# A change to a kernel

A Trainium2 kernel in Tile. Each change is traced through the code before it is run; then its result is given, and at the end why.

## The inputs

From the reference program:

~~~python
D_MODEL = 1024
BATCH = 1
SEQ = 1024
DEPTH = 1
POOL_GROUPS = 4
POOL_WINDOWS = (2, 4, 8, 16)
POOL_GROUP_W = 128
POOL_W = POOL_GROUPS * POOL_GROUP_W
POOL_OUT_GROUP_W = D_MODEL // POOL_GROUPS
ATTN_HEADS = 16
HEAD_DIM = 64
ATTN_W = ATTN_HEADS * HEAD_DIM
Q_BLOCK = 128
N_BRANCH = 2
IN_W = POOL_W + 3 * ATTN_W + ATTN_HEADS + N_BRANCH * D_MODEL
PEER_HEADS = 8
N_KEYS = 128
N_EXPERTS = N_KEYS * N_KEYS
PEER_HALF = 128
PEER_KEY_DIM = 2 * PEER_HALF
PEER_TOPK = 16
TOK_CHUNK = 128
N_MOD = 6
EPS = 1e-6
NEG_INF = -1e30
kernel_name = "hybrid_pool_fox_peer_adaln_block"
_drawn_inputs = setup_inputs
def setup_inputs(seed: int = 0) -> dict:
    key = jax.random.key(seed)
    ks = jax.random.split(key, 20)
    nrm = jax.random.normal
    d = D_MODEL
    x = nrm(ks[0], (BATCH, SEQ, d), jnp.float32)
    c = nrm(ks[1], (BATCH, d), jnp.float32)
    w_mod = nrm(ks[2], (DEPTH, d, N_MOD * d), jnp.float32) * (0.5 * d ** -0.5)
    b_mod = nrm(ks[3], (DEPTH, N_MOD * d), jnp.float32) * 0.02
    norm1_g = 1.0 + 0.02 * nrm(ks[4], (DEPTH, d), jnp.float32)
    w_in = nrm(ks[5], (DEPTH, d, IN_W), jnp.float32) * d ** -0.5
    b_f = jax.random.uniform(ks[6], (DEPTH, ATTN_HEADS), jnp.float32, 1.0, 4.0)
    w_pool = nrm(ks[7], (DEPTH, POOL_GROUPS, POOL_GROUP_W, POOL_OUT_GROUP_W), jnp.float32) * POOL_GROUP_W ** -0.5
    pool_scale = 1.0 + 0.02 * nrm(ks[8], (DEPTH, d), jnp.float32)
    w_out = nrm(ks[9], (DEPTH, d, d), jnp.float32) * d ** -0.5
    norm2_g = 1.0 + 0.02 * nrm(ks[10], (DEPTH, d), jnp.float32)
    peer_w_query = nrm(ks[11], (DEPTH, d, PEER_HEADS * PEER_KEY_DIM), jnp.float32) * d ** -0.5
    peer_sub_keys = nrm(ks[12], (DEPTH, PEER_HEADS, 2, N_KEYS, PEER_HALF), jnp.float32) * PEER_HALF ** -0.5
    peer_u = nrm(ks[13], (DEPTH, N_EXPERTS, d), jnp.float32) * d ** -0.5
    peer_v = nrm(ks[14], (DEPTH, N_EXPERTS, d), jnp.float32) * PEER_HEADS ** -0.5
    final_g = 1.0 + 0.02 * nrm(ks[15], (d,), jnp.float32)
    return {"x": x, "c": c, "w_mod": w_mod, "b_mod": b_mod, "norm1_g": norm1_g,
            "w_in": w_in, "b_f": b_f, "w_pool": w_pool, "pool_scale": pool_scale,
            "w_out": w_out, "norm2_g": norm2_g, "peer_w_query": peer_w_query,
            "peer_sub_keys": peer_sub_keys, "peer_u": peer_u, "peer_v": peer_v,
            "final_g": final_g}
def setup_inputs(seed=0):
    import zlib
    import numpy as np
    out = dict(_drawn_inputs(seed))
    spreads = {}
    factors = {'norm1_g': 5.014, 'pool_scale': 19.243, 'norm2_g': 31.448, 'final_g': 7.76}
    for name, (base, spread) in spreads.items():
        noise = np.random.default_rng([zlib.crc32(name.encode()), seed]).standard_normal(out[name].shape)
        drawn = base * np.exp(spread * noise) if base else spread * noise
        out[name] = __import__('jax').numpy.asarray(drawn.astype(out[name].dtype))
    for name, factor in factors.items():
        out[name] = (out[name] * factor).astype(out[name].dtype)
    return out
~~~

## The kernel

This version passes the check below. Parts that the changes do not touch are left out, as marked.

~~~python
from contextlib import ExitStack
import concourse.bass as bass
import concourse.tile as tile
from concourse import mybir
from concourse._compat import with_exitstack
F = mybir.dt.float32
R = mybir.dt.float32r
BF = mybir.dt.bfloat16
I32 = mybir.dt.int32
U32 = mybir.dt.uint32
AF = mybir.ActivationFunctionType
OP = mybir.AluOpType
AX = mybir.AxisListType
S = 1024
D = 1024
NCH = 8
HEADS = 16
PH = 8
TOPK = 16
WINDOWS = (2, 4, 8, 16)
EPS = 1e-6
NEG = -1e30
PHASES = ((0, 512), (512, 256), (768, 256))
DT0, DT1 = 1, 6
ND = (DT1 - DT0) * 128
NH = ND // 2
NC16 = ND // 16
GBUFS = 3
GMORE = 2
GSTEP = 1.46
CHW = 3.0
GC = 0.9
GE = 1
WO = 0
XJ = 5
HP = 500
WX = (0, 0, 0)
RATES = (0.75, 0.6, 0.68, 0.7)
WL = ((0, 1), (0, 1), (0, 1))
C_U, C_Q, C_K, C_V, C_F, C_GA, C_GB = 0, 4, 12, 20, 28, 29, 37
@with_exitstack
def block_kernel(ctx: ExitStack, tc: tile.TileContext, I, out, dbg=None):
    nc = tc.nc
    PS = bass.MemoryType.PSUM
    cst = ctx.enter_context(tc.tile_pool(name="cst", bufs=1))
    dram = ctx.enter_context(tc.tile_pool(name="dram", bufs=1, space=bass.MemoryType.DRAM))
    psum = ctx.enter_context(tc.tile_pool(name="psum", bufs=1, space=PS))
    sel = ctx.enter_context(tc.tile_pool(name="sel", bufs=1))
    gp = ctx.enter_context(tc.tile_pool(name="gp", bufs=1))
    W = {"i": 0, "m": 0}
    bg = {"todo": [], "credit": 0.0, "rate": 1.0}
    def tick(us):
        bg["credit"] += us * bg["rate"]
        while bg["todo"] and bg["credit"] > 0:
            cost = next(bg["todo"][0], None)
            if cost is None:
                bg["todo"].pop(0)
            else:
                bg["credit"] -= cost
        bg["credit"] = min(bg["credit"], 0.0)
    def drain(n=0):
        while len(bg["todo"]) > n:
            for _ in bg["todo"][0]:
                pass
            bg["todo"].pop(0)
    def z_tile(name="z"):
        return psum.tile([128, 512], F, name=name, tag="z", bufs=2)
    bank = {"n": 0, "free": True}
    def g_tile(name="G"):
        return psum.tile([128, 512], F, name=name, tag="G", bufs=1)
    def s_tile(name="s"):
        bank["n"] += 1
        if bank["free"] and bank["n"] % 3 == 0:
            return g_tile(name)
        return psum.tile([128, 512], F, name=name, tag="s", bufs=2)
    def pt_tile(name="pt"):
        return psum.tile([128, 512], F, name=name, tag="pt", bufs=2)
    def o_tile(name="o"):
        return psum.tile([128, 512], F, name=name, tag="o", bufs=1)
    ones = cst.tile([128, 128], F, name="ones")
    nc.vector.memset(ones, 1.0)
    ident = cst.tile([128, 128], F, name="ident")
    nc.gpsimd.affine_select(ident, ones, pattern=[[-1, 128]], compare_op=OP.is_equal, fill=0.0,
                            base=0, channel_multiplier=1)
    identb = cst.tile([128, 128], BF, name="identb")
    nc.vector.tensor_copy(identb, ident)
    onef = cst.tile([128, 128], F, name="onef")
# ... lines 88 to 91 left out
    maskb = cst.tile([128, 128], BF, name="maskb")
    nc.vector.tensor_copy(maskb, ones)
    iota = cst.tile([128, 128], F, name="iota")
    nc.gpsimd.iota(iota, pattern=[[1, 128]], base=0, channel_multiplier=0,
                   allow_small_or_imprecise_dtypes=True)
    epsc = cst.tile([128, 1], F, name="epsc")
    nc.vector.memset(epsc, EPS)
    corr = cst.tile([128, 4, 16], F, name="corr")
# ... lines 100 to 103 left out
    g1c = cst.tile([128, 8], F, name="g1c")
    g2c = cst.tile([128, 8], F, name="g2c")
    psc = cst.tile([128, 8], F, name="psc")
    bfc = cst.tile([16, 1], F, name="bfc")
    bm = cst.tile([128, 48], F, name="bm")
    modc = cst.tile([128, 48], F, name="modc")
    mts = cst.tile([48, 128], F, name="mts")
    uhist = cst.tile([128, 4, 16], F, name="uhist")
    nc.vector.memset(uhist, 0.0)
    flast = cst.tile([16, 1], F, name="flast")
# ... lines 114 to 116 left out
    modr = dram.tile([48, 128], F, name="modr")
    Fd = dram.tile([16, 2, S], F, name="Fd")
    kdh, kdl, vdh, vdl = {}, {}, {}, {}
    x1d = [dram.tile([128, D], F, name=f"x1d{t}") for t in range(8)]
    h2d = [dram.tile([128, D], F, name=f"h2d{t}") for t in range(8)]
    x1dT = dram.tile([128, 8, ND], F, name="x1dT")
    h2dT = [dram.tile([128, 8, ND], F, name=f"h2dT{x}") for x in range(2)]
    Gd = dram.tile([16, 128, NC16, 128], F, name="Gd")
# ... lines 125 to 128 left out
    rs8 = cst.tile([128, 8], F, name="rs8")
    def mod_cols(cb, lo, hi, bias=True):
        for i in range(lo, hi):
            wm = gp.tile([128, D], F, name="wm", tag="g", bufs=GBUFS)
            d = nc.sync.dma_start(wm, I["w_mod"][i * 128:(i + 1) * 128, :])
            if lo >= 16:
                tc.keep_in_program_order(d)
            nc.vector.scalar_tensor_tensor(wm, wm, 1.0, cb, op0=OP.mult, op1=OP.mult,
                                           accum_out=modc[:, i:i + 1])
        if bias:
            nc.vector.tensor_add(modc[:, lo:hi], modc[:, lo:hi], bm[:, lo:hi])
    def mod_first(cb):
        m2 = modc[:, 0:16].rearrange("p (a k) -> p k a", a=2)
        b2 = bm[:, 0:16].rearrange("p (a k) -> p k a", a=2)
        for k in range(8):
            mod_cols(cb, k, k + 1, False)
            mod_cols(cb, 8 + k, 9 + k, False)
            nc.vector.tensor_add(m2[:, k], m2[:, k], b2[:, k])
            nc.vector.scalar_tensor_tensor(sc1[:, k:k + 1], sc1[:, k:k + 1], 1.0, g1c[:, k:k + 1],
                                           op0=OP.add, op1=OP.mult)
    def rstd_rest():
        t1 = PHASES[1][0] // 128
        ss = cst.tile([128, 8 - t1], F, name="ssr")
        for i in range(t1, 8):
            xt = gp.tile([128, D], F, name="wm", tag="g", bufs=GBUFS)
            nc.sync.dma_start(xt, I["x"][i * 128:(i + 1) * 128, :])
            nc.scalar.activation(xt, xt, AF.Square, accum_out=ss[:, i - t1:i - t1 + 1])
            yield 1.0
        nc.scalar.activation(ss, ss, AF.Sqrt, scale=1.0 / D, bias=epsc)
        nc.vector.reciprocal(rs8[:, t1:8], ss)
    def mod_rest(cb):
        nc.sync.dma_start(g2c, I["norm2_g"])
        for i in range(16, 48):
            yield 2.0
            mod_cols(cb, i, i + 1)
        nc.vector.scalar_tensor_tensor(sc2, sc2, 1.0, g2c, op0=OP.add, op1=OP.mult)
    def mod_rows():
        mt = pt_tile("mt")
        nc.tensor.transpose(mt[:48, :128], modc, ident)
        nc.scalar.activation(mts, mt[:48, :128], AF.Copy)
        nc.sync.dma_start(modr, mts)
    def mod_row(i):
        return modr[8 * i:8 * i + 8, :].rearrange("a b -> (a b)").partition_broadcast(128)
    def rms(src, kind):
        ss = cst.tile([128, 4], F, name="ss", tag="ss" + kind, bufs=2)
        for h in range(2):
            junk = s_tile("junk")
            nc.scalar.activation(junk, src[:, h * 512:h * 512 + 512], AF.Square, accum_out=ss[:, h:h + 1])
        return rstd(ss)
    def rstd(ss):
        nc.vector.tensor_add(ss[:, 2:3], ss[:, 0:1], ss[:, 1:2])
        nc.scalar.activation(ss[:, 3:4], ss[:, 2:3], AF.Sqrt, scale=1.0 / D, bias=epsc)
        nc.vector.reciprocal(ss[:, 3:4], ss[:, 3:4])
        return ss[:, 3:4]
    def mv(dst, src):
        fix = lambda a: a.bitcast(F) if a.dtype == R else a
        return nc.sync.dma_start(fix(dst), fix(src))
    def split(hi, lo, src, eng_lo):
        nc.scalar.activation(hi, src, AF.Copy)
        eng_lo.tensor_tensor(lo, src, hi.bitcast(F), op=OP.subtract)
    wcount = [0, (1, 1)]
    def wl_eng():
        wcount[0] += 1
        on_dve, per = wcount[1]
        return nc.vector if wcount[0] % per < on_dve else nc.gpsimd
    def load_w(src, eng=None):
        wr = W["p"].tile([128, 8, 128], F, name="wr", tag="wr", bufs=2)
        nc.sync.dma_start(wr, src)
        W["i"] = (W["i"] + 1) % (W["n"] + W["m"])
        wp, n = (W["p"], W["n"]) if W["i"] < W["n"] else (W["x"], W["m"])
        wh = wp.tile([128, 8, 128], R, name="wh", tag="wh", bufs=n)
        wl = wp.tile([128, 8, 128], R, name="wl", tag="wl", bufs=n)
        split(wh, wl, wr, eng or wl_eng())
        return wh, wl
    def w_row(name):
        return W["p"].tile([128, 8, 128], F, name=name, tag="wr", bufs=2).rearrange("p a b -> p (a b)")
    def mm3(ps, ah, al, bh, bl, start, stop):
        nc.tensor.matmul(ps, ah, bh, start=start, stop=False)
        nc.tensor.matmul(ps, ah, bl, start=False, stop=False)
        nc.tensor.matmul(ps, al, bh, start=False, stop=stop)
    class Ph:
        pass
    def tpool(name, side):
        return tc.alloc_tile_pool(name=name, bufs=1, side=side, reuse_waits="tile")
    def head(p):
# ... lines 214 to 217 left out
        c.KL = c.t0 + c.n
        c.near = "right" if p % 2 == 0 else "left"
        c.far = "left" if p % 2 == 0 else "right"
        c.big = tpool(f"big{p}", c.near)
        c.pooled, c.res = {}, {}
        n = c.n
        def tile_(tag, bufs=1, dt=F, w=None):
            if tag == "full" and w is None:
                return tile_(tag, bufs, dt, n + 16)[:, :n]
            return c.big.tile([128, w or n], dt, name=tag, tag=tag, bufs=bufs)
        def p_tile(name):
            return c.big.tile([128, D], F, name=name, tag="P", bufs=4 if n == 256 else 6)
        c.tile, c.p_tile = tile_, p_tile
        c.xs = W["xs"] if p else x_rows(c)
        return c
    def cols(tile_, n):
        v = tile_.rearrange("p (k t) -> p k t", t=n)
        return v, [v[:, k] for k in range(D // n)]
    def load_cols(p, row):
        t0, n = PHASES[p]
        per = D // n
        tiles, xs = [], []
        for b in range(8 // per):
            v, ks = cols(row(), n)
            nc.sync.dma_start(v, I["xt"][:, b * per:(b + 1) * per, t0:t0 + n])
            tiles.append(v)
            xs += ks
        return tiles, xs
    def rstd_T(c, ss):
        rs = c.tile("sc", 1)
        nc.scalar.activation(rs, ss, AF.Sqrt, scale=1.0 / D, bias=epsc)
        nc.vector.reciprocal(rs, rs)
        return rs
    def spread(c, rs):
        NQ = rs.shape[1]
        dg = c.tile("full", 3, w=c.n + 16)[:, :NQ * 128]
        for i in range(NQ):
            nc.vector.tensor_scalar(dg[:, i * 128:(i + 1) * 128], ident, rs[:, i:i + 1], None, op0=OP.mult)
        pt = pt_tile()[:, :NQ * 128]
        nc.tensor.matmul(pt, onef, dg, start=True, stop=True)
        return pt
    def x_rows(c):
        xs = []
        for i in range(c.NQ):
            xt = c.p_tile("xt")
            nc.sync.dma_start(xt, I["x"][i * 128:(i + 1) * 128, :])
            nc.vector.tensor_scalar(xt, xt, rms(xt, "a"), None, op0=OP.mult)
            xs.append(xt)
        return xs
    def x_cols(p, c):
        t0, n = PHASES[p]
        tiles, xs = load_cols(p, lambda: W["xq"].tile([128, D], F, name="xq", tag="xq", bufs=2))
        pt = spread(c, rs8[:, t0 // 128:(t0 + n) // 128])
        rsb = c.tile("full", 3, w=c.n + 16)[:, :n]
        nc.scalar.activation(rsb, pt, AF.Copy)
        for v in tiles:
            nc.vector.tensor_tensor(v, v, rsb[:, None, :].to_broadcast([128, D // n, n]), op=OP.mult)
        return xs
    def to_T(c, xs, rsb, sc, sh, th, tl, srcs):
        ws = [load_w(src) for src in srcs]
        zs = [(z_tile() if i < 2 else s_tile("z"))[:, :c.n] for i in range(len(srcs))]
        def mm(k):
            for z, (wh, wl) in zip(zs, ws):
                mm3(z, wh[:, k], wl[:, k], th[:, k], tl[:, k], k == 0, k == 7)
        for k in range(8):
            full = c.tile("full", 3)
            if len(xs) < 8:
                src = pt_tile()[:, :c.n]
                for i in range(c.NQ):
                    nc.tensor.transpose(src[:, i * 128:(i + 1) * 128], xs[i][:, k * 128:(k + 1) * 128], ident)
            elif rsb is None:
                src = xs[k]
            else:
                src = full
                nc.vector.tensor_tensor(full, xs[k], rsb, op=OP.mult)
# ... lines 293 to 299 left out
    def head2(c):
        n, t0 = c.n, c.t0
        c.hTh = c.big.tile([128, 8, n], R, name="hTh", tag="A")
        c.hTl = c.big.tile([128, 8, n], R, name="hTl", tag="B")
        cols = (C_F,) + ((C_U, C_GA, C_GB, C_Q) if c.p == 0 else ())
        zs = to_T(c, c.xs, None, sc1, sh1, c.hTh, c.hTl, [I["w_in"][i] for i in cols])
        z = zs[0]
        c.pre = dict(zip(cols[1:], zs[1:]))
        zf, e1 = (c.tile("full", 3)[:16] for _ in range(2))
# ... lines 309 to 316 left out
        fhl = c.big.tile([48, n], R, name="fhl", tag="fhl", bufs=1)
# ... lines 318 to 323 left out
    def proj(c, src, xh, xl):
        wh, wl = load_w(src)
        z = z_tile()[:, :c.n]
        for k in range(8):
            mm3(z, wh[:, k], wl[:, k], xh[:, k], xl[:, k], k == 0, k == 7)
        tick(24 * c.n * 0.00043)
        return z
    def w_in(c, i):
        return c.pre.pop(i) if i in c.pre else proj(c, I["w_in"][i], c.hTh, c.hTl)
    def u_unit(c, j):
        g, n = j // 2, c.n
# ... lines 335 to 343 left out
        while step < w:
            nx = c.tile("full", 3, w=n + 16)
# ... lines 346 to 350 left out
        pl = c.tile("full", 3)
        nc.vector.scalar_tensor_tensor(pl, cur[:, 16:], 1.0 / w, u[:, 16:], op0=OP.mult, op1=OP.subtract)
        ph = c.tile("plh", 1, R)
        plo = c.tile("pll", 1, R)
# ... lines 355 to 357 left out
        wh = c.big.tile([128, 256], R, name="wph", tag="wph", bufs=1)
        wl = c.big.tile([128, 256], R, name="wpl", tag="wpl", bufs=1)
        split(wh, wl, wr, nc.gpsimd)
        c.pooled[g] = (ph, plo, wh, wl)
    def g_unit(c, j):
        n = c.n
        z = w_in(c, C_GA + j)
        sA = c.tile("sA", 2)
        nc.scalar.activation(sA, z, AF.Tanh, scale=0.5)
        z2 = w_in(c, C_GB + j)
        sB = c.tile("sB", 2)
        nc.scalar.activation(sB, z2, AF.Tanh, scale=0.5)
        c.res[j] = (sA, sB)
        if not (c.p == 0 and j == 0):
            p_unit(c, j)
    def p_unit(c, j):
        sA, sB = c.res[j]
        n = c.n
        ph, plo, wh, wl = c.pooled[j // 2]
        E = slice((j % 2) * 128, (j % 2) * 128 + 128)
        z3 = z_tile()[:, :n]
        mm3(z3, wh[:, E], wl[:, E], ph, plo, True, True)
        nc.vector.scalar_tensor_tensor(sA, sA, 1.0, z3, op0=OP.add, op1=OP.mult)
    def phase(c, nxt):
# ... lines 382 to 388 left out
        def m_tile(tag, bufs=1, dt=F):
            return kq.tile([128, n], dt, name=tag, tag=tag, bufs=bufs)
        KS1, KS2, QS1, QS2 = {}, {}, {}, {}
        for a in range(2):
            lo = slice(64, 128) if a == 0 else slice(0, 64)
            KS1[a] = kq.tile([128, KL], R, name=f"ks1_{a}")
            KS2[a] = kq.tile([128, KL], R, name=f"ks2_{a}")
            nc.gpsimd.memset(KS2[a][lo].bitcast(F), 0.0)
            for s in range(2):
                QS1[s, a] = kq.tile([128, n], R, name=f"qs1_{s}{a}")
                QS2[s, a] = kq.tile([128, n], R, name=f"qs2_{s}{a}")
                nc.gpsimd.memset(QS2[s, a][lo].bitcast(F), 1.0)
        VH = kq.tile([128, KL // 128, 128], R, name="vh")
        VL = kq.tile([128, KL // 128, 128], R, name="vl")
        yd = [[dram.tile([128, n], F, name=f"yd{p}_{j}_{x}") for x in range(2)] for j in range(8)]
        def q_unit(j):
            s = j % 2
            z = w_in(c, C_Q + j)
            for a in range(2):
                H = slice(a * 64, a * 64 + 64)
                L = slice(64 - a * 64, 128 - a * 64)
                nc.scalar.activation(QS1[s, a][H], z[H], AF.Copy, scale=0.125)
                nc.scalar.activation(QS2[s, a][H], z[H], AF.Copy, scale=0.125)
                nc.vector.scalar_tensor_tensor(QS1[s, a][L], z[H], 0.125, QS1[s, a][H].bitcast(F),
                                               op0=OP.mult, op1=OP.subtract)
        def k_unit(j):
            z = w_in(c, C_K + j)
            T = slice(t0, t0 + n)
            for a in range(2):
                H = slice(a * 64, a * 64 + 64)
                L = slice(64 - a * 64, 128 - a * 64)
# ... lines 420 to 424 left out
                if not last:
                    kh = dram.tile([64, n], F, name=f"kdh{p}_{j}{a}")
                    kl = dram.tile([64, n], F, name=f"kdl{p}_{j}{a}")
# ... lines 428 to 430 left out
                for pp, (pt0, pn) in enumerate(PHASES[:p]):
                    TT = slice(pt0, pt0 + pn)
# ... lines 433 to 435 left out
        def v_unit(j):
            z = w_in(c, C_V + j)
            vt = c.tile("full", 3)
            nc.scalar.activation(vt, z, AF.Copy)
            pv = pt_tile()[:, :n]
            for i in range(NQ):
                nc.tensor.transpose(pv[:, i * 128:(i + 1) * 128], vt[:, i * 128:(i + 1) * 128], ident)
            B = slice(qb0, qb0 + NQ)
            pv3 = pv.rearrange("p (k e) -> p k e", k=NQ)
            split(VH[:, B], VL[:, B], pv3, nc.vector)
            if not last:
                vh = dram.tile([128, NQ, 128], F, name=f"vdh{p}_{j}")
                vl = dram.tile([128, NQ, 128], F, name=f"vdl{p}_{j}")
# ... lines 449 to 451 left out
            for pp, (pt0, pn) in enumerate(PHASES[:p]):
                BB = slice(pt0 // 128, (pt0 + pn) // 128)
                mv(VH[:, BB], vdh[pp, j])
                mv(VL[:, BB], vdl[pp, j])
        def att_units(j):
# ... lines 457 to 459 left out
            dn = mi.tile([128, NQ, 2, 2], F, name="dn", tag="dn", bufs=2)
            units = []
            def s_part(a, q, Pt):
                i = qb0 + q
                Lk = (i + 1) * 128
                Q = slice(q * 128, q * 128 + 128)
                parts = [(c, min(c + 512, Lk)) for c in range(0, Lk, 512)]
                mx = mi.tile([128, 2], F, name="mx", tag="mx", bufs=4)
                tiles = []
                for x, (c0, c1) in enumerate(parts):
                    sp = s_tile()
                    w = c1 - c0
                    dg = c1 == Lk
# ... lines 473 to 480 left out
                for x, ((c0, c1), sp) in enumerate(zip(parts, tiles)):
                    nc.scalar.activation(Pt[:, c0:c1], sp[:, :c1 - c0], AF.Exp, bias=mx[:, 0:1],
                                         accum_out=dn[:, q, a, x:x + 1])
                if len(parts) == 2:
                    nc.vector.tensor_add(dn[:, q, a, 0:1], dn[:, q, a, 0:1], dn[:, q, a, 1:2])
            def r_unit(pi):
                Qs = slice(2 * pi, 2 * pi + 2)
                rr = dn[:, Qs, :, 1]
                nc.vector.reciprocal(rr, dn[:, Qs, :, 0])
                re = mi.tile([128, 2, 2, 64], F, name="re", tag="re", bufs=1)
                nc.scalar.activation(re, rr[:, :, :, None].to_broadcast([128, 2, 2, 64]), AF.Copy)
                pr = pt_tile()
                for b in range(2):
                    nc.tensor.matmul(pr[:, b * 128:b * 128 + 128], re[:, b].rearrange("p a e -> p (a e)"), ident,
                                     start=True, stop=True)
                nc.scalar.activation(rb[:, pi * 256:pi * 256 + 256], pr[:, :256], AF.Copy, scale=0.5)
            def s_unit(a, pi, Ps):
                for b in range(2):
                    Pt = p_tile("P")
                    s_part(a, 2 * pi + b, Pt)
                    Ps.append(Pt)
                    tick(0.11 * (qb0 + 2 * pi + b + 1))
            def o_unit(a, pi, Ps):
                i1 = qb0 + 2 * pi + 1
                H = slice(a * 64, a * 64 + 64)
                o = o_tile()
                for kg in range(0, i1 + 1, 2):
                    pt = pt_tile()
                    lastg = kg + 1 == i1
                    for c in range(2):
                        kb = kg + c
                        K = slice(kb * 128, kb * 128 + 128)
                        off = c * 256
                        if kb < i1:
                            nc.tensor.transpose(pt[:, off:off + 128], Ps[0][:, K], ident)
                            off += 128
                        nc.tensor.transpose(pt[:, off:off + 128], Ps[1][:, K], ident)
                    w = 384 if lastg else 512
                    th = mi.tile([128, 512], R, name="th", tag="th", bufs=2)
                    tl = mi.tile([128, 512], R, name="tl", tag="tl", bufs=2)
                    split(th[:, :w], tl[:, :w], pt[:, :w], nc.vector)
                    for c in range(2):
                        kb = kg + c
                        w0 = 128 if kb == i1 else 256
                        T = slice(c * 256, c * 256 + w0)
                        mm3(o[:, 256 - w0:256], VH[:, kb], VL[:, kb], th[:, T], tl[:, T], kb == 0, kb == i1)
                tick(0.55 * (i1 + 1))
                C = slice(pi * 256, pi * 256 + 256)
                nc.vector.tensor_tensor(num[H, C], o[H, :256], rb[H, C], op=OP.mult)
            def fin():
# ... lines 531 to 533 left out
                if j == 7:
                    split(c.yh[:, j], c.yl[:, j], num, nc.vector)
                else:
                    yh = m_tile("yh", 1, R)
                    yl = m_tile("yl", 1, R)
# ... lines 539 to 543 left out
            PS_ = {}
            def su(a, pi):
                PS_[a, pi] = []
                units.append(lambda: s_unit(a, pi, PS_[a, pi]))
            def ou(a, pi):
                units.append(lambda: o_unit(a, pi, PS_[a, pi]))
# ... lines 550 to 565 left out
        for j in range(8):
            if j == XJ and p < 2:
                W["xs"] = x_cols(p + 1, c)
            au, fin = att_units(j)
            fill = [] if j < (GE if p else 1) else [lambda: u_unit(c, j), lambda: g_unit(c, j)]
            if j < 7:
                fill.append(lambda: q_unit(j + 1))
# ... lines 573 to 577 left out
            if j == 7:
                c.yh = big.tile([128, 8, n], R, name="yTh", tag="A")
                c.yl = big.tile([128, 8, n], R, name="yTl", tag="B")
# ... lines 581 to 589 left out
        if p == 2:
# ... lines 591 to 593 left out
            W["h2"] = [hx.tile([128, 8, ND], R, name=f"h2x{x}", tag=f"h2x{x}") for x in range(2)]
        nc_ = nxt()
        tiles, x1 = load_cols(p, lambda: p_tile("x1"))
        ss = o_tile()[:, :n]
        sa = c.tile("sc", 1)
        for e in range(8):
# ... lines 600 to 603 left out
            if e == 0:
                nc.scalar.activation(sa, x1[e], AF.Square)
                continue
            sq = c.tile("full", 3)
            nc.scalar.activation(sq, x1[e], AF.Square)
            if e < 7:
                nc.vector.tensor_tensor(sa, sa, sq, op=OP.add)
            else:
                nc.tensor.matmul(ss, onef, sa, start=True, stop=False)
                nc.tensor.matmul(ss, onef, sq, start=False, stop=True)
        if nc_:
            u_unit(nc_, 0)
            for g in range(GE):
                g_unit(nc_, g)
        rsb = rstd_T(c, ss)
        h2h = big.tile([128, 8, n], R, name="h2h", tag="A")
        h2l = big.tile([128, 8, n], R, name="h2l", tag="B")
# ... lines 621 to 623 left out
        if dl:
            T = slice(dl[0] * 128, dl[-1] * 128 + 128)
# ... lines 626 to 631 left out
        if gl:
            rows = [p_tile("row") for _ in gl]
            rs = {}
            for i, row in zip(gl, rows):
                for hf in range(2):
                    pt = pt_tile()
                    for k in range(4):
                        nc.tensor.transpose(pt[:, k * 128:(k + 1) * 128],
                                            x1[hf * 4 + k][:, i * 128:(i + 1) * 128], ident)
                    nc.scalar.activation(row[:, hf * 512:hf * 512 + 512], pt, AF.Copy)
                nc.sync.dma_start(x1d[qb0 + i], row)
                rs[i] = rms(row, "a")
            s2r, sh2r = p_tile("s2r"), p_tile("sh2r")
            nc.sync.dma_start(s2r, mod_row(4))
            nc.sync.dma_start(sh2r, mod_row(3))
            for i, row in zip(gl, rows):
                nc.vector.scalar_tensor_tensor(row, row, rs[i], s2r, op0=OP.mult, op1=OP.mult)
                nc.gpsimd.tensor_tensor(row, row, sh2r, op=OP.add)
                nc.sync.dma_start(h2d[qb0 + i], row)
        tv = [sel.tile([128, PH, 2, 16], F, name="mv", tag="mv", bufs=4) for _ in range(NQ)]
        tx = [sel.tile([128, PH, 2, 16], U32, name="mxi", tag="mxi", bufs=4) for _ in range(NQ)]
        for ch in range(16):
            h, half = ch // 2, ch % 2
            z = proj(c, I["w_query"][ch], h2h, h2l) if ch else z0
            if p == 2 and ch % 2:
                for x in range(2):
                    tc.keep_in_program_order(mv(W["h2"][x][:, ch // 2], h2dT[x][:, ch // 2]))
            q2 = c.tile("full", 3)
            nc.scalar.activation(q2, z, AF.Copy)
            ky = big.tile([128, 128], F, name="ky", tag="ky", bufs=2)
            nc.sync.dma_start(ky, I["keys"][ch])
            ps = pt_tile()[:, :n]
            for i in range(NQ):
                nc.tensor.matmul(ps[:, i * 128:(i + 1) * 128], q2[:, i * 128:(i + 1) * 128], ky,
                                 start=True, stop=True)
            sc = big.tile([128, n], F, name="sc", tag="sc", bufs=1)
            nc.scalar.activation(sc, ps, AF.Copy)
            for i in range(NQ):
                s_ = sc[:, i * 128:(i + 1) * 128]
                m_, x_ = tv[i][:, h, half], tx[i][:, h, half]
                tmp = sel.tile([128, 128], F, name="tmp", tag="tmp", bufs=2)
# ... lines 673 to 679 left out
    def choose(tt, mv_, mx_):
        yield 0.0
        dense = DT0 <= tt < DT1
        buf = sel.tile([128, 1024], F, name="cand", tag="cand", bufs=1)
        cand = buf[:, :PH * 96].rearrange("p (h x) -> p h x", h=PH)
        oh = buf.rearrange("p (h k x) -> p h k x", h=PH, k=16)
        pk = sel.tile([128, 896], F, name="pk", tag="pk", bufs=1)
# ... lines 687 to 693 left out
        ts = sel.tile([128, PH, 16], F, name="ts", tag="ts", bufs=1)
        ti = sel.tile([128, PH, 16], U32, name="ti", tag="ti", bufs=1)
        for h in range(PH):
            tmp = sel.tile([128, 128], F, name="tmp", tag="tmp", bufs=2)[:, :96]
# ... lines 698 to 706 left out
        u0 = sel.tile([128, 128], U32, name="u0", tag="u0", bufs=1)
# ... lines 708 to 712 left out
        nc.vector.scalar_tensor_tensor(ra, w0, -2.0, ra, op0=OP.add, op1=OP.max)
        nc.vector.tensor_scalar(u0, tif, 2, None, op0=OP.logical_shift_right)
        nc.vector.tensor_copy(w0, u0)
        nc.vector.scalar_tensor_tensor(ra, w0, -8.0, ra, op0=OP.add, op1=OP.max)
        nc.vector.scalar_tensor_tensor(rb, ra, -16.0, pf, op0=OP.mult, op1=OP.add)
        nc.vector.scalar_tensor_tensor(w0, ra, -8.0, pf, op0=OP.mult, op1=OP.add)
        nc.vector.scalar_tensor_tensor(rb, w0, -16.0, rb, op0=OP.add, op1=OP.max)
        nc.vector.scalar_tensor_tensor(w0, ra, -4.0, pf, op0=OP.mult, op1=OP.add)
        nc.vector.scalar_tensor_tensor(rb, w0, -32.0, rb, op0=OP.add, op1=OP.max)
        mxf = pk[:, 640:896].rearrange("p (h a k) -> p h a k", h=PH, a=2)
        nc.vector.tensor_copy(mxf, mx_)
        for half, r, dst in ((0, ra, w0), (1, rb, w1)):
            r4 = r.rearrange("p (h k) -> p h k", k=16)
            for part, to in ((0, dst), (1, pf)):
                for x in range(8):
                    v = mxf[:, :, half, part * 8 + x:part * 8 + x + 1].to_broadcast([128, PH, 16])
                    nc.vector.scalar_tensor_tensor(oh[:, :, :, x], r4, float(part * 8 + x), v,
                                                   op0=OP.is_equal, op1=OP.mult)
                    if x % 4 == 3:
                        yield 0.8
                nc.vector.tensor_reduce(to, oh.rearrange("p h k x -> p (h k) x"), axis=AX.X, op=OP.add)
                yield 1.1
            nc.vector.tensor_add(dst, dst, pf)
        gt = sel.tile([128, PH, 16], F, name="gate", tag="gated" if dense else f"gate{tt}", bufs=1)
        nc.vector.tensor_tensor(gt, ts, ts[:, :, 0:1].to_broadcast([128, PH, 16]), op=OP.subtract)
        nc.scalar.activation(gt, gt, AF.Exp)
        dn = sel.tile([128, PH], F, name="dn", tag="dn", bufs=1)
        nc.vector.tensor_reduce(dn, gt, axis=AX.X, op=OP.add)
        nc.vector.reciprocal(dn, dn)
        nc.vector.tensor_tensor(gt, gt, dn[:, :, None].to_broadcast([128, PH, 16]), op=OP.mult)
        gf = gt.rearrange("p h k -> p (h k)")
        if not dense or (dbg and "idx" in dbg):
            ix = sel.tile([128, 128], I32, name=f"idx{tt}")
            nc.vector.scalar_tensor_tensor(ix, w0, 128.0, w1, op0=OP.mult, op1=OP.add)
            idx[tt] = ix
            gate[tt] = gf
        yield CHW
        if dense:
            tr = W["gb"].tile([128, 3, 128], F, name="pairT", tag="pairT", bufs=DT1 - DT0)
            pt = pt_tile()
            for x, src in enumerate((w0, w1, gf)):
                nc.tensor.transpose(pt[:, x * 128:(x + 1) * 128], src, ident)
            nc.scalar.activation(tr, pt[:, :384].rearrange("p (a b) -> p a b", a=3), AF.Copy)
            pairT[tt] = tr
        if dbg and "idx" in dbg:
            nc.sync.dma_start(dbg["idx"][tt * 128:(tt + 1) * 128], ix)
            nc.sync.dma_start(dbg["gate"][tt * 128:(tt + 1) * 128], gate[tt])
    X = {"i": 0, "p": None}
    def g_row(name):
        X["i"] = (X["i"] + 1) % (GBUFS + (GMORE if X["p"] else 0))
        if X["i"] < GBUFS:
            return gp.tile([128, D], F, name=name, tag="g", bufs=GBUFS)
        return X["p"].tile([128, D], F, name=name, tag="g", bufs=GMORE)
    def gather(table, col):
        g = g_row("g")
        d = nc.gpsimd.indirect_dma_start(out=g, out_offset=None, in_=table,
                                         in_offset=bass.IndirectOffsetOnAxis(ap=col, axis=0))
        tc.keep_in_program_order(d)
        return g
    def experts(tt):
        h2 = gp.tile([128, D], F, name="h2", tag="ha", bufs=1)
        nc.sync.dma_start(h2, h2d[tt])
        dots = gp.tile([128, 128], F, name="dots", tag="dots", bufs=1)
        for k in range(128):
            yield GSTEP
            g = gather(I["peer_u"], idx[tt][:, k:k + 1])
            nc.vector.scalar_tensor_tensor(g, g, 1.0, h2, op0=OP.mult, op1=OP.mult, accum_out=dots[:, k:k + 1])
        nc.scalar.activation(dots, dots, AF.Gelu)
        nc.vector.tensor_mul(dots, dots, gate[tt])
        acc = gp.tile([128, D], F, name="acc", tag="ha", bufs=1)
        for k in range(128):
            yield GSTEP
            g = gather(I["peer_v"], idx[tt][:, k:k + 1])
            if k == 0:
                nc.vector.tensor_scalar(acc, g, dots[:, 0:1], None, op0=OP.mult)
            else:
                nc.vector.scalar_tensor_tensor(acc, g, dots[:, k:k + 1], acc, op0=OP.mult, op1=OP.add)
        yield GSTEP
        r0 = g_row("r0")
        nc.sync.dma_start(r0, mod_row(5))
        nc.vector.tensor_tensor(acc, acc, r0, op=OP.mult)
        r1, r2 = g_row("r1"), g_row("r2")
        nc.sync.dma_start(r1, x1d[tt])
        nc.sync.dma_start(r2, I["final_g"].partition_broadcast(128))
        finish(tt, acc, r1, r2, "g")
    def finish(tt, acc, r1, r2, kind):
        nc.vector.tensor_tensor(acc, acc, r1, op=OP.add)
        rs = rms(acc, kind)
        nc.vector.scalar_tensor_tensor(acc, acc, rs, r2, op0=OP.mult, op1=OP.mult)
        nc.sync.dma_start(out[tt * 128:(tt + 1) * 128, :], acc)
    def gates(gb, tt):
        Gb = {}
        tr = pairT[tt]
        dg = gb.tile([128, 2, 128], F, name="dg", tag="dg", bufs=1)
        du = gb.tile([128, 128], I32, name="du", tag="du", bufs=1)
        nc.vector.tensor_copy(du, tr[:, 1])
        nc.vector.tensor_scalar(du, du, 4, None, op0=OP.logical_shift_right)
        nc.vector.tensor_copy(dg[:, 0], du)
        nc.vector.scalar_tensor_tensor(dg[:, 1], dg[:, 0], -16.0, tr[:, 1], op0=OP.mult, op1=OP.add)
        def digits(c):
            T = slice(c * 16, c * 16 + 16)
            hi = gb.tile([128, 16, 8], F, name="hi", tag="hi", bufs=2)
            lo = gb.tile([128, 16, 16], F, name="lo", tag="lo", bufs=2)
            for o, d, n in ((hi, 0, 8), (lo, 1, 16)):
                nc.vector.tensor_tensor(o, iota[:, None, :n].to_broadcast([128, 16, n]),
                                        dg[:, d, T][:, :, None].to_broadcast([128, 16, n]), op=OP.is_equal)
            nc.gpsimd.tensor_tensor(hi, hi, tr[:, 2, T][:, :, None].to_broadcast([128, 16, 8]), op=OP.mult)
            return hi, lo
        def prep(q):
            if q % 4 == 0:
                Gb["d"] = digits(q // 4)
            hi, lo = Gb["d"]
            T = slice(q * 4, q * 4 + 4)
            X = slice(q % 4 * 4, q % 4 * 4 + 4)
            o1 = gb.tile([128, 4, 128], F, name="o1", tag="o1", bufs=3)
            o2 = gb.tile([128, 4, 8, 16], F, name="o2", tag="o2", bufs=3)
            nc.gpsimd.tensor_tensor(o2, hi[:, X, :, None].to_broadcast([128, 4, 8, 16]),
                                    lo[:, X, None, :].to_broadcast([128, 4, 8, 16]), op=OP.mult)
            nc.vector.tensor_tensor(o1, iota[:, None, :].to_broadcast([128, 4, 128]),
                                    tr[:, 0, T][:, :, None].to_broadcast([128, 4, 128]), op=OP.is_equal)
            return o1, o2.rearrange("p t a b -> p t (a b)")
        def use(q, o1, o2):
            c, r = divmod(q, 4)
            if r == 0:
                Gb[0] = gb.tile([128, 16, 8, 16], F, name="Gb", tag="Gb", bufs=2)
            ps = g_tile()
            for b in range(4):
                nc.tensor.matmul(ps[:, b * 128:(b + 1) * 128], o1[:, b], o2[:, b], start=True, stop=True)
            nc.scalar.activation(Gb[0][:, :, :, 4 * r:4 * r + 4].rearrange("p g i t -> p t (g i)"),
                                 ps.rearrange("p (t i) -> p t i", t=4), AF.Copy)
            if r == 3:
                nc.sync.dma_start(Gd[:, :, (tt - DT0) * 8 + c, :].rearrange("g p x -> p g x"),
                                  Gb[0].rearrange("p g i t -> p g (i t)"))
        last = None
        for q in range(32):
            yield GC
            cur = prep(q)
            if last:
                yield 0.1
                use(q - 1, *last)
            last = cur
        use(31, *last)
    def dense_experts():
        h2h, h2l = W["h2"]
        wcount[1] = (0, 1)
        dd = tpool("dd", "right")
        W["x"], W["m"], W["i"] = dd, 1, 2
        X["p"] = dd
        acc = dd.tile([128, 8, ND], F, name="accT")
        A = {}
        def up(e):
            if e % 8 == 0:
                A["G"] = dd.tile([128, NC16, 8, 16], F, name="Gg", tag="Gg", bufs=1)
                nc.sync.dma_start(A["G"], Gd[e // 8].rearrange("p c (i t) -> p c i t", i=8))
            wh, wl = load_w(I["ut"][e])
            G = A["G"][:, :, e % 8, :]
            A[e] = []
            for h in range(2):
                z = (z_tile() if h == 0 else pt_tile())[:, :NH]
                T = slice(h * NH, h * NH + NH)
                for k in range(8):
                    mm3(z, wh[:, k], wl[:, k], h2h[:, k, T], h2l[:, k, T], k == 0, k == 7)
                ge = dd.tile([128, NH], F, name="ge", tag="ge", bufs=3)
                ah = dd.tile([128, NH], R, name="ah", tag="ah", bufs=16)
                al = dd.tile([128, NH], R, name="al", tag="al", bufs=16)
                nc.scalar.activation(ge, z, AF.Gelu)
                ge3 = ge.rearrange("p (c t) -> p c t", t=16)
                nc.vector.tensor_tensor(ge3, ge3, G[:, h * NC16 // 2:(h + 1) * NC16 // 2], op=OP.mult)
                split(ah, al, ge, nc.vector)
                A[e].append((ah, al))
                tick(12 * ND * 0.00043)
        def down(gr, c):
            wh, wl = load_w(I["vt"][gr * 8 + c], nc.vector if c % 4 else nc.gpsimd)
            for h in range(2):
                o = s_tile("oT")[:, :NH]
                T = slice(h * NH, h * NH + NH)
                for i in range(8):
                    ah, al = A[gr * 8 + i][h]
                    mm3(o, wh[:, i], wl[:, i], ah, al, i == 0, i == 7)
                if gr == 0:
                    nc.vector.tensor_copy(acc[:, c, T], o)
                else:
                    nc.vector.tensor_tensor(acc[:, c, T], acc[:, c, T], o, op=OP.add)
                if gr == 15:
                    nc.vector.scalar_tensor_tensor(acc[:, c, T], acc[:, c, T], gt2[:, c:c + 1], A["x1"][:, c, T],
                                                   op0=OP.mult, op1=OP.add)
            tick(24 * ND * 0.00043)
        for gr in range(16):
            for i in range(8):
                up(gr * 8 + i)
            if gr == 15:
                A["x1"] = W["hx"].tile([128, 8, ND], F, name="h2x0", tag="h2x0")
                fg = W["hx"].tile([128, ND // 128, D], F, name="h2x1", tag="h2x1")
                nc.sync.dma_start(A["x1"], x1dT)
                nc.sync.dma_start(fg[:, 0], I["final_g"].partition_broadcast(128))
            for i in range(8):
                down(gr, i)
        rows = A["G"].rearrange("p a b c -> p (a b c)")
        for i in range(DT1 - DT0):
            tt = DT0 + i
            ps = [pt_tile() if i % 2 == 0 else z_tile() for _ in range(2)]
            ss = cst.tile([128, 4], F, name="ss", tag="ssd", bufs=2)
            for hf, pt in enumerate(ps):
                for c in range(4):
                    nc.tensor.transpose(pt[:, c * 128:(c + 1) * 128],
                                        acc[:, hf * 4 + c, i * 128:(i + 1) * 128], ident)
                nc.scalar.activation(s_tile("junk"), pt, AF.Square, accum_out=ss[:, hf:hf + 1])
            rs = rstd(ss)
            yt = rows[:, i * D:i * D + D]
            for hf, pt in enumerate(ps):
                H = slice(hf * 512, hf * 512 + 512)
                nc.vector.scalar_tensor_tensor(yt[:, H], pt, rs, fg[:, 0, H], op0=OP.mult, op1=OP.mult)
            nc.sync.dma_start(out[tt * 128:(tt + 1) * 128, :], yt)
        W["m"], X["p"] = 0, None
        drain()
        dd.release()
    W["p"], W["n"] = tpool("wp", "right"), 2
    cb = gp.tile([128, D], F, name="cb", tag="ha", bufs=1)
    nc.sync.dma_start(cb, I["c"].partition_broadcast(128))
    c = head(0)
    mod_first(cb)
    nc.sync.dma_start(bfc, I["b_f"])
    nc.sync.dma_start(psc, I["pool_scale"])
    nc.vector.tensor_scalar(psc, psc, 0.5, None, op0=OP.mult)
    W["x"] = tpool("w0", "left")
    W["m"] = 3
    head2(c)
    W["m"] = 0
    W["x"].release()
    u_unit(c, 0)
    g_unit(c, 0)
    bg["todo"] += [rstd_rest(), mod_rest(cb)]
    def next_head(p):
        def f():
            if p == 1:
                drain()
                mod_rows()
            return head(p)
        return f
    W["xq"] = tpool("xq", "left")
    c, ch = phase(c, next_head(1))
    gb = W["gb"] = tpool("gb", "right")
    bank["free"] = False
    late = [experts(tt) for tt in range(DT0)]
    bg["todo"] = ch[:DT0] + [f for i in range(DT0, 4) for f in (ch[i], gates(gb, i))]
    bg["rate"] = RATES[0]
    c, ch = phase(c, next_head(2))
    W["xq"].release()
    bg["todo"] += [f for i in range(4, DT1) for f in (ch[i - 4], gates(gb, i))][:-1] + late
    bg["rate"] = RATES[1]
    c, ch = phase(c, lambda: None)
    rest_ = late if late[0] in bg["todo"] else []
    bg["todo"] = [f for f in bg["todo"] if f not in late]
    drain()
    gb.release()
    bank["free"] = True
    bg["todo"] = ch + rest_ + [experts(tt) for tt in range(DT1, 8)]
    bg["rate"] = RATES[2]
    dense_experts()
    W["hx"].release()
    W["p"].release()
_OUT = (1, 1024, 1024)
def _layout(inputs):
    import numpy as np
    g = {k: np.asarray(v) for k, v in inputs.items()}
    def col(a):
        return np.ascontiguousarray(a.reshape(-1, 128).T)
    def chunks(w):
        return np.ascontiguousarray(w.reshape(8, 128, -1, 128).transpose(2, 1, 0, 3))
    w = g["w_in"][0]
    o_f = 512 + 3 * 1024
    w_in = np.concatenate([chunks(w[:, :o_f]), chunks(w[:, o_f:o_f + 128]), chunks(w[:, o_f + 16:])])
    return {
        "xt": np.ascontiguousarray(g["x"][0].T.reshape(8, 128, 1024).transpose(1, 0, 2)),
        "x": np.ascontiguousarray(g["x"][0]),
        "c": np.ascontiguousarray(g["c"][0]),
        "w_mod": np.ascontiguousarray(g["w_mod"][0].T),
        "b_mod": col(g["b_mod"][0]),
        "norm1_g": col(g["norm1_g"][0]),
        "norm2_g": col(g["norm2_g"][0]),
        "pool_scale": col(g["pool_scale"][0]),
        "b_f": np.ascontiguousarray(g["b_f"][0].reshape(16, 1)),
        "w_in": w_in,
        "w_pool": np.ascontiguousarray(g["w_pool"][0]),
        "w_out": chunks(g["w_out"][0]),
        "w_query": chunks(g["peer_w_query"][0]),
        "keys": np.ascontiguousarray(g["peer_sub_keys"][0].transpose(0, 1, 3, 2).reshape(16, 128, 128)),
        "peer_u": np.ascontiguousarray(g["peer_u"][0]),
        "ut": np.ascontiguousarray(g["peer_u"][0].reshape(128, 128, 8, 128).transpose(1, 3, 2, 0)),
        "vt": np.ascontiguousarray(g["peer_v"][0].reshape(128, 16, 8, 8, 128).transpose(1, 3, 0, 2, 4)).reshape(128, 128, 8, 128),
        "peer_v": np.ascontiguousarray(g["peer_v"][0]),
        "final_g": np.ascontiguousarray(g["final_g"]),
    }
def kernel(**inputs):
    import concourse.bacc as _bacc
    import concourse.tile as _tile
    from concourse.bass_utils import run_bass_kernel_spmd as _run
    nc = _bacc.Bacc("TRN2", target_bir_lowering=False, num_devices=1)
    lay = _layout(inputs)
    I = {n: nc.dram_tensor(n, a.shape, mybir.dt.from_np(a.dtype), kind="ExternalInput").ap() for n, a in lay.items()}
    out = nc.dram_tensor("out_0", [S, D], F, kind="ExternalOutput").ap()
    with _tile.TileContext(nc, schedule_with_timeline_sim=True) as tc:
        block_kernel(tc, I, out)
    r = _run(nc, [lay], core_ids=[0])
    return r.results[0]["out_0"].reshape(_OUT)
~~~

## The check

Each version is built for the chip and then run in the instruction-level simulator with its race detector on. The run must end, and the outputs must be finite and agree with the reference within bounds. A version can fail by a data race, a semaphore race, a deadlock, NaN or inf, wrong values, a read of memory that it has not written, or a refusal by the build. The simulator fills memory that was never written with NaN and refuses most reads of bytes that still belong to an earlier tile. Tile gives a tile its slot at its first write; tiles of one tag take their slots in the order in which the code first writes them, while other ready work may be reordered; a deadlock over slots is found when the kernel is built. The race detector takes semaphore waits and drains, with what follows from them, as order. Queue order serves between TensorE's matmuls and transposes, except in the row-tile case below; on another engine it does not order a compute instruction's write after an earlier compute instruction's read, whatever the distance. It also counts as data races, when nothing orders them, two engines on one PSUM bank and 32-partition quadrant, reads included; two matmuls from different row tiles of one tiling mode into one bank and quadrant; and two Pool instructions in which different Q7 cores both read or both write the same 16 partitions, the cores being counted from each operand's start partition. A wait on an engine's compute instruction covers its earlier compute instructions. Most reads of SBUF or PSUM bytes last written under another tensor's name are refused, padding included.

## Change 1, to the kernel above

~~~diff
--- before.py
+++ after.py
@@ -910,15 +910,15 @@
         rows = A["G"].rearrange("p a b c -> p (a b c)")
         for i in range(DT1 - DT0):
             tt = DT0 + i
-            ps = [pt_tile() if i % 2 == 0 else z_tile() for _ in range(2)]
+            ps = [f() for f in ((pt_tile, pt_tile), (z_tile, z_tile), (o_tile, g_tile))[i % 3]]
             ss = cst.tile([128, 4], F, name="ss", tag="ssd", bufs=2)
+            yt = rows[:, i * D:i * D + D]
             for hf, pt in enumerate(ps):
                 for c in range(4):
                     nc.tensor.transpose(pt[:, c * 128:(c + 1) * 128],
                                         acc[:, hf * 4 + c, i * 128:(i + 1) * 128], ident)
-                nc.scalar.activation(s_tile("junk"), pt, AF.Square, accum_out=ss[:, hf:hf + 1])
+                nc.scalar.activation(yt[:, hf * 512:hf * 512 + 512], pt, AF.Square, accum_out=ss[:, hf:hf + 1])
             rs = rstd(ss)
-            yt = rows[:, i * D:i * D + D]
             for hf, pt in enumerate(ps):
                 H = slice(hf * 512, hf * 512 + 512)
                 nc.vector.scalar_tensor_tensor(yt[:, H], pt, rs, fg[:, 0, H], op0=OP.mult, op1=OP.mult)
~~~

### Trace

1. The hunks, in order.
- `ps = [f() for f in (...)[i % 3]]`: the bank pair rotates over pt/pt, z/z, o/G instead of pt/z.
- `yt = rows[:, i * D:i * D + D]` moves above the transposes.
- The Square's elementwise result goes to `yt[:, hf * 512:hf * 512 + 512]` in SBUF instead of `s_tile("junk")` in PSUM. Ten `s_tile` calls vanish, so `bank["n"]` advances less.

2. Names and shapes. All four helpers take a defaulted name and are enclosing-scope functions. The subscript `[i % 3]` belongs to the comprehension's outermost iterable, so it uses the loop's `i`. `DT1 - DT0` is 5: i=0 gives pt/pt, 1 z/z, 2 o/G, 3 pt/pt, 4 z/z. Each tile is [128, 512] F, one 2 KiB bank. The tags hold z 2, G 1, s 2, pt 2, o 1: eight banks before and after, so there is no growth.

3. Can a pair want more slots than its tag has? At i=0 both pt slots are needed; earlier pt tiles are the h=1 z tiles in `up`, whose last reader is the Gelu. At i=3 the same slots wait for i=0's Square and `scalar_tensor_tensor` reads, neither of which needs anything from i=3. z repeats this between i=1 and i=4. Two slots suffice.

4. Can o or G be held for ever? The last printed earlier o tile is phase 2's `ss = o_tile()[:, :n]`, last read by the Sqrt in `rstd_T`. G is handed out by `s_tile` at every third call once `bank["free"] = True`. In `down` such a tile is finished by the acc operations before the next call, and in `rms` by one activation. `gates` also takes G, but `drain()` precedes `gb.release()` and `dense_experts()`. No `tick` runs inside the tail loop, so no background generator falls between `g_tile()` at i=2 and its uses. The later `drain()` comes after all five iterations. G's order is therefore earlier s tiles, then i=2's tile: no cycle.

5. Does the changed `bank["n"]` matter? It could only alter which later `rms` junk, if there is any, lands on G. Each such junk tile has one access and then goes free, and the last reader of i=2's G tile does not depend on it, so any phase of the count works.

6. Bounds of the new write. `rows` flattens `[128, NC16, 8, 16]` with NC16 = 40: 5120 floats. At i=0, hf=0 the Square writes 0..511; at i=2, 2048..3071 over both halves; at i=4, hf=1 it ends at 5119. In range, fp32. Per the Trainium skill's ScalarE page, an ACTIVATE may use SBUF or PSUM operands and also give an accumulator output, so PSUM in and SBUF out is legal.

7. Does ScalarE now overwrite gate data still being read? The last readers of `A["G"]` are the DVE multiplies `ge3 = ge3 * G` at e=127. ScalarE is a different engine, so a wait is needed. `rows` is a view of that same tile, so Tile tracks the write after read. The data also forces it: the Square reads transposes of `acc`, written by DVE in `down(15, c)`; those follow the multiplies, through `ah` and `al` into the matmuls.

8. Two writers of `yt` now: ScalarE's Square, then DVE's normalised row. Could the Square land last? DVE's final operation takes `rs`; `rstd` adds `ss[:, 0:1]` and `ss[:, 1:2]`, both accumulators of the two Squares, so both halves are complete before DVE rewrites them. The output is also tracked as write after write. The output DMA reads `yt` only after the DVE writes, and the next i uses a disjoint 1024 floats. Nothing reads the squares, so no wrong value escapes.

9. PSUM conflicts. While PE transposes hf=1, ScalarE may read hf=0: different banks in every pair. DVE's reads of each bank follow `rs`, hence follow both Squares. Four transposes fill columns 0..511, so the Square reads no unwritten word, even in z banks formerly used for only 320 columns. Each transpose starts its own columns and accumulates nothing, so clearing bits over the bank, which the Trainium skill's PSUM page describes, loses no sum.

10. Release: `dd.release()` follows `drain()`, and the out DMAs are tracked accessors of the Gg tile. `fg`, `acc` and `ss` are untouched.

11. Forecast. No fault was found. The riskiest new access is the Square writing into the gate tile that DVE later rewrites; the dependence through `accum_out=ss[:, hf:hf + 1]` and `rs` closes it. The left-out parts of `choose` and `fin` are not needed for this. The version should pass.

Verdict before the run: it passes the check (chance of passing: 94 in 100).

### Result

The version passed the check.

## Why change 1 passed

A near version deadlocked:

~~~text
DeadlockException: Deadlock detected!
Tile junk_37919 (needed by I-37920, InstActivation from kernel.py::919) is waiting for a slot of tag 'G' of pool 'psum' (bufs=1); all of that tag's slots are held by G_37907.
If the tiles on a line above must be live at the same time, raise bufs= for their tag or give some of them another tag.
  line 1014, in kernel: with _tile.TileContext(nc, schedule_with_timeline_sim=True) as tc:
~~~

From that version to this one:

~~~diff
--- before.py
+++ after.py
@@ -913,11 +913,11 @@
             ps = [f() for f in ((pt_tile, pt_tile), (z_tile, z_tile), (o_tile, g_tile))[i % 3]]
             ss = cst.tile([128, 4], F, name="ss", tag="ssd", bufs=2)
+            yt = rows[:, i * D:i * D + D]
             for hf, pt in enumerate(ps):
                 for c in range(4):
                     nc.tensor.transpose(pt[:, c * 128:(c + 1) * 128],
                                         acc[:, hf * 4 + c, i * 128:(i + 1) * 128], ident)
-                nc.scalar.activation(s_tile("junk"), pt, AF.Square, accum_out=ss[:, hf:hf + 1])
+                nc.scalar.activation(yt[:, hf * 512:hf * 512 + 512], pt, AF.Square, accum_out=ss[:, hf:hf + 1])
             rs = rstd(ss)
-            yt = rows[:, i * D:i * D + D]
             for hf, pt in enumerate(ps):
                 H = slice(hf * 512, hf * 512 + 512)
~~~

The place where this could most easily break is i=2, where `ps` is `(o_tile, g_tile)`. The tag `G` has `bufs=1`, so `ps[1]` holds its only slot from its first transpose until the DVE `scalar_tensor_tensor` that reads `pt` with `rs`. `rs` needs both halves of `ss`, and the hf=1 Square reads `ps[1]`, so that Square must run while `G` is held.

The near version wrote each Square's unused result to `s_tile("junk")`. With `bank["free"] = True`, `s_tile` returns `g_tile(name)` at every third call. Its message shows `junk_37919` waiting for the `G` slot held by `G_37907`, which is likely `ps[1]` of i=2. The blocked activation is likely the hf=1 Square, since the hf=0 Square precedes the first write of `ps[1]` in the code. The Square waits for the slot, the slot waits for the normalise, and the normalise waits for `rs`, hence for the Square.

This version writes the Square to `yt[:, hf * 512:hf * 512 + 512]`, inside the `Gg` tile, so no tile of the loop asks for `G` while it is held. DVE's rewrite of `yt` follows through `accum_out` and `rs`.

The rule is that a slot is freed only after its tile's last access, here the last reader. It comes from the message and the tag's `bufs=1`.

The trace in hindsight. The forecast was right. Step 4 decided it: the one-slot tags were followed through the loop, and "no background generator falls between `g_tile()` at i=2 and its uses" holds, since no `tick` runs there. Step 1 recorded that ten `s_tile` calls vanish (5 trips times 2 halves), but no step said that one of those calls could have asked for `G` while `ps[1]` held it. Step 11 instead called the `yt` write the riskiest access; step 8 closes that write correctly. The result settles the slot question of step 4 and the SBUF ordering of steps 7 and 8 for the checker; a run on a chip is not run.

To carry over. When a change lets a loop hold a one-slot PSUM tag, check every helper called before that tile's last reader for a rotating path that can hand out the same tag, and check whether that last reader depends on the instruction that writes the helper's tile.
